# A change to a kernel

A Trainium2 kernel in raw Bass. Each change is traced through the code before it is run; then its result is given, and at the end why.

## The inputs

From the reference program:

~~~python
D_MODEL = 1024
BATCH = 1
SEQ = 256
DEPTH = 2
CTX_LEN = 256
GRID_W = 64
N_MOD = 9
NORM_EPS = 1e-6
D_FF = 2816
ATTN_HEADS = 8
ATTN_KV_HEADS = 2
ATTN_GROUP = ATTN_HEADS // ATTN_KV_HEADS
ATTN_HEAD_DIM = 128
WINDOW = 128
ATTN_BLOCK = 128
ROPE_THETA = 10000.0
GLA_HEADS = 4
GLA_KEY_DIM = 128
GLA_VALUE_DIM = 256
GLA_GATE_RANK = 16
GLA_GATE_TEMP = 16.0
GLA_CHUNK = 64
ATTN_Q_W = ATTN_HEADS * ATTN_HEAD_DIM
ATTN_KV_W = ATTN_KV_HEADS * ATTN_HEAD_DIM
GLA_K_W = GLA_HEADS * GLA_KEY_DIM
GLA_V_W = GLA_HEADS * GLA_VALUE_DIM
CTX_SIDE_COLS = (ATTN_KV_W, ATTN_KV_W, GLA_K_W, GLA_V_W, GLA_GATE_RANK, GLA_GATE_RANK)
QUERY_SIDE_COLS = (ATTN_Q_W, GLA_K_W, GLA_V_W, D_MODEL, D_MODEL)
N_CTX_SIDE = sum(CTX_SIDE_COLS)
IN_COLS = N_CTX_SIDE + sum(QUERY_SIDE_COLS)
kernel_name = 'hybrid_flow_backbone_block'
_drawn_inputs = setup_inputs
def setup_inputs(seed: int = 0) -> dict:
    key = jax.random.key(seed)
    ks = jax.random.split(key, 24)
    f32 = jnp.float32
    def nrm(k, shape, scale):
        return jax.random.normal(k, shape, f32) * scale
    return {
        'x': nrm(ks[0], (BATCH, SEQ, D_MODEL), 1.0),
        'c': nrm(ks[1], (BATCH, D_MODEL), 1.0),
        'ctx': nrm(ks[2], (BATCH, CTX_LEN, D_MODEL), 1.0),
        'c_ctx': nrm(ks[3], (D_MODEL,), 1.0),
        'w_mod': nrm(ks[4], (DEPTH, D_MODEL, N_MOD * D_MODEL), 0.5 * D_MODEL ** -0.5),
        'b_mod': nrm(ks[5], (DEPTH, N_MOD * D_MODEL), 0.02),
        'norm_w': 1.0 + nrm(ks[6], (DEPTH, 3, D_MODEL), 0.02),
        'ffn1_w13': nrm(ks[7], (DEPTH, D_MODEL, 2 * D_FF), D_MODEL ** -0.5),
        'ffn1_w2': nrm(ks[8], (DEPTH, D_FF, D_MODEL), D_FF ** -0.5),
        'ffn2_w13': nrm(ks[9], (DEPTH, D_MODEL, 2 * D_FF), D_MODEL ** -0.5),
        'ffn2_w2': nrm(ks[10], (DEPTH, D_FF, D_MODEL), D_FF ** -0.5),
        'w_in': nrm(ks[11], (DEPTH, D_MODEL, IN_COLS), D_MODEL ** -0.5),
        'q_norm_w': 1.0 + nrm(ks[12], (DEPTH, ATTN_HEAD_DIM), 0.02),
        'k_norm_w': 1.0 + nrm(ks[13], (DEPTH, ATTN_HEAD_DIM), 0.02),
        'attn_sink': nrm(ks[14], (DEPTH, ATTN_HEADS), 0.5),
        'gla_gate_w_fwd': nrm(ks[15], (DEPTH, GLA_GATE_RANK, GLA_K_W), GLA_GATE_RANK ** -0.5),
        'gla_gate_b_fwd': nrm(ks[16], (DEPTH, GLA_K_W), 0.1),
        'gla_gate_w_bwd': nrm(ks[17], (DEPTH, GLA_GATE_RANK, GLA_K_W), GLA_GATE_RANK ** -0.5),
        'gla_gate_b_bwd': nrm(ks[18], (DEPTH, GLA_K_W), 0.1),
        'gla_norm_w': 1.0 + nrm(ks[19], (DEPTH, GLA_VALUE_DIM), 0.02),
        'w_branch_attn': nrm(ks[20], (DEPTH, ATTN_Q_W, D_MODEL), ATTN_Q_W ** -0.5),
        'w_branch_gla': nrm(ks[21], (DEPTH, GLA_V_W, D_MODEL), GLA_V_W ** -0.5),
        'w_out': nrm(ks[22], (DEPTH, D_MODEL, D_MODEL), D_MODEL ** -0.5),
    }
def setup_inputs(seed=0):
    import zlib
    import numpy as np
    out = dict(_drawn_inputs(seed))
    spreads = {}
    factors = {'norm_w': 6.308,
     'q_norm_w': 8.0,
     'k_norm_w': 8.0,
     'attn_sink': 8.0,
     'gla_gate_w_fwd': 2.927,
     'gla_gate_b_fwd': 8.0,
     'gla_gate_w_bwd': 2.771,
     'gla_gate_b_bwd': 8.0,
     'gla_norm_w': 8.0}
    for name, (base, spread) in spreads.items():
        noise = np.random.default_rng([zlib.crc32(name.encode()), seed]).standard_normal(out[name].shape)
        drawn = base * np.exp(spread * noise) if base else spread * noise
        out[name] = jnp.asarray(drawn.astype(out[name].dtype))
    for name, factor in factors.items():
        out[name] = (out[name] * factor).astype(out[name].dtype)
    return out
~~~

## The kernel

This version passes the check below. Parts that the changes do not touch are left out, as marked.

~~~python
from contextlib import ExitStack
import numpy as np
import concourse.bass as bass
import concourse.mybir as mybir
F32 = mybir.dt.float32
F32R = mybir.dt.float32r
U8 = mybir.dt.uint8
ALU = mybir.AluOpType
ACT = mybir.ActivationFunctionType
AX = mybir.AxisListType
P = 128
D = 1024
LN_EXP = "natural_log_exp_and_others"
KT = D // P
S = 256
T2 = 2 * S
NTB = T2 // P
DEPTH = 2
N_MOD = 9
EPS = 1e-6
D_FF = 2816
# ... lines 22 to 31 left out
UW = 256
UN = KT * UW
# ... lines 34 to 62 left out
START = schedule()
# ... lines 64 to 80 left out
def hybrid_backbone(nc, a, out):
    ctx = ExitStack()
    with ctx:
        def sb(name, shape, dt=F32, stack=ctx):
            return stack.enter_context(nc.sbuf_tensor(name, shape, dt))
        def sem(name):
            return ctx.enter_context(nc.semaphore(name))
        PS = ctx.enter_context(nc.psum_tensor("PS", [P, 8, 512], F32))
        xT = sb("xT", [P, KT, T2])
        hH = sb("hH", [P, KT, T2], F32R)
        hL = sb("hL", [P, KT, T2], F32R)
        raw = sb("raw", [P, 2, UN])
        WH = sb("WH", [P, 2, UN], F32R)
        WL = sb("WL", [P, 2, UN], F32R)
# ... lines 95 to 102 left out
        ident = sb("ident", [P, P])
# ... lines 104 to 121 left out
        with ExitStack() as r:
            xin = sb("xin", [P, NTB, D], stack=r)
            rows = sb("rows", [P, 4, P], stack=r)
# ... lines 125 to 132 left out
        with ExitStack() as r:
# ... lines 134 to 148 left out
            with ExitStack() as r2:
# ... lines 150 to 155 left out
                with ExitStack() as r3:
                    lrT = sb("lrT", [P, T2], F32R, stack=r3)
                    gkq = sb("gkq", [P, 2, 2, T2], stack=r3)
                    gvn = sb("gvn", [P, NTB, DV], stack=r3)
# ... lines 160 to 165 left out
                    st = sb("st", [P, 6, DV], stack=r3)
                    dec = sb("dec", [P, 2, NTB], stack=r3)
        const_in = sem("const_in")
# ... lines 169 to 174 stand in the diff
        gw_zero = sem("gw_zero")
        gw_hi = sem("gw_hi")
        gw_lo = sem("gw_lo")
# ... lines 178 to 180 left out
        raw_in = [sem("raw_in0"), sem("raw_in1")]
        hi_ready = sem("hi_ready")
        lo_ready = sem("lo_ready")
        half_done = sem("half_done")
        y_done = sem("y_done")
        out_half = sem("out_half")
        vec_t = sem("vec_t")
        vec_ready = sem("vec_ready")
        cond_silu = sem("cond_silu")
# ... lines 190 to 202 left out
        x_t = sem("x_t")
        x_ready = sem("x_ready")
# ... lines 205 to 218 left out
        h_hi = sem("h_hi")
        h_ready = sem("h_ready")
# ... lines 221 to 223 left out
        gate_in = [sem("gate_in0"), sem("gate_in1")]
# ... lines 225 to 242 left out
        ident_in = sem("ident_in")
# ... lines 244 to 296 left out
        w13_d = [a[w][l].rearrange("(k p) c -> p k c", p=P) for l in range(DEPTH) for w in ("ffn1_w13", "ffn2_w13")]
# ... lines 298 to 301 left out
        def half(t, par, e, rows):
            if rows:
                return t[:, par, e * UN // 2:(e + 1) * UN // 2]
            return t[:, par, :].rearrange("p (k e c) -> p e k c", k=KT, e=2)[:, e]
# ... lines 306 to 343 left out
            return t[:, par, :].rearrange("p (k c) -> p k c", k=KT)[:, :, 2 * RANK * at:2 * RANK * (at + count)]
        def conditions(v):
            return range(1 if v >= X_ONLY else 2)
# ... lines 347 to 353 stand in the diff
        def norm_tokens(n):
            return T2 if n < 5 else S
        def halves(n):
            cs = range(norm_tokens(n) // S)
            return [(kt, c) for kt in range(FULL[n]) for c in cs] + [(kt, c) for c in cs for kt in range(FULL[n], KT)]
        def half_at(n, kt, c):
            return sum(len(halves(m)) for m in range(n)) + halves(n).index((kt, c)) + 1
        def adds_c(n):
            return (ADDED - 1) * (n - n // 3)
# ... lines 363 to 368 stand in the diff
            l, j = divmod(n, 3)
            u = START[("attn_proj", l)] if j == 1 else START[("ffn_in", 2 * l + j // 2)]
            return u, u + 1
        PAIR_OF = {START[("ffn_in", k)] + f: (f % 2, GROUPS * k + f // 2 + 1) for k in range(2 * DEPTH) for f in range(FT)}
# ... lines 373 to 382 stand in the diff
                dst = raw[:, n % 2, :].rearrange("p (k c) -> p k c", k=shape)
                sp.dma_start(dst, view).then_inc(raw_in[n % 2], 16)
            def load_pair(n, f, view):
                if n >= 2:
                    sp.wait_ge(lo_ready, 2 * n - 2)
                dst = raw[:, n % 2, :].rearrange("p (k e c) -> p e k c", k=KT, e=2)
                sp.dma_start(dst[:, 0], view[:, :, f * P:(f + 1) * P]).then_inc(raw_in[n % 2], 16)
                sp.dma_start(dst[:, 1], view[:, :, D_FF + f * P:D_FF + (f + 1) * P]).then_inc(gate_in[f % 2], 16)
            def load_first(kt, part):
                src = a["w_mod"][0][kt * P:(kt + 1) * P, 0:MW].rearrange("p (v e c) -> p e v c", v=2, e=2)[:, part]
                sp.dma_start(first_view(kt, part), src).then_inc(mfirst_in[part][kt], 16)
            def load_mod(p):
                (l, j), kt = divmod(FIRST_MODS + p // KT, N_MOD), p % KT
                if p == KT * (MODS_IN_FFN[1][0] - FIRST_MODS):
                    sp.wait_ge(br_done, 2 * KT)
                if p == KT * (LAST_MOD - FIRST_MODS):
                    sp.wait_ge(br_done, 4 * KT)
                if p < 2:
                    sp.wait_ge(mod_mm, p + 1)
# ... lines 402 to 413 stand in the diff
            for dst, name in ((swap, "c_swap"), (ropeC, "c_cos"), (ropeS, "c_sin"), (amask, "c_amask")):
                sp.dma_start(dst[:], a[name]).then_inc(const_in, 16)
            def load_gates(l):
                sp.wait_ge(gw_zero, l + 1)
                sp.dma_start(gw_raw[0:RANK, 0, :], a["gla_gate_w_fwd"][l]).then_inc(gw_in, 16)
                sp.dma_start(gw_raw[RANK:2 * RANK, 1, :], a["gla_gate_w_bwd"][l]).then_inc(gw_in, 16)
            for k in range(2 * DEPTH):
                l = k // 2
                if k % 2 == 1:
                    n = START[("attn_proj", l)]
                    cols = [COL["av"], COL["ak"]] + [COL["aq"] + j * UW for j in range(4)]
# ... lines 425 to 434 left out
                    sp.wait_ge(lo_ready, 2 * n - 2)
                    sp.dma_start(low_rank(raw, n % 2), win_d[l][:, :, COL["lr"]:COL["lr"] + 2 * RANK]).then_inc(raw_in[n % 2], 16)
# ... lines 437 to 459 left out
                for f in range(FT + 2):
# ... lines 461 to 465 left out
                    if k == 3 and f == 3:
                        sp.wait_ge(m_ready, DEPTH * KT)
# ... lines 468 to 474 left out
            for b in range(4):
                tok, own = b // 2, slice(b % 2 * 512, (b % 2 + 1) * 512)
                sp.wait_ge(out_ready, b + 1)
                sp.dma_start(out[0][tok * P:(tok + 1) * P, own], xout[:, tok, own]).then_inc(out_in_dram, 16)
            sp.wait_ge(out_in_dram, 16 * 4)
        @block.gpsimd
        def _(pool):
# ... lines 482 to 484 left out
            def diffs(l, q):
# ... lines 486 to 493 left out
                for v, m in enumerate(LEVELS):
# ... lines 495 to 506 left out
                    nc.gpsimd.tensor_tensor(ov[:, 1, :, 0, :], bv[:, 1, :, 0, :], bm, ALU.subtract).then_inc(lv_diff, 1)
# ... lines 508 to 514 left out
            for l in range(DEPTH):
# ... lines 516 to 518 left out
                nc.gpsimd.memset(gw_raw[:], 0.0).then_inc(gw_zero, 1)
                add_squares(3 * l + 1)
                for h in range(GH):
# ... lines 522 to 527 stand in the diff
            act.dma_start(rows[0:48, 3, :], a["norm_w"].rearrange("l j (r p) -> (l j r) p", p=P)).then_inc(rows_in, 16)
            for at, name in ((Q_NORM, "q_norm_w"), (K_NORM, "k_norm_w"), (BIAS_F, "gla_gate_b_fwd"),
                             (BIAS_B, "gla_gate_b_bwd"), (GLA_NORM, "gla_norm_w")):
                src = a[name].rearrange("l (r p) -> (l r) p", p=P)
                act.dma_start(rows[64 + at:64 + at + src.shape[0], 3, :], src).then_inc(rows_in, 16)
            def prep(n, rows=False, only=None):
                if n >= N_UNITS:
                    return
                act.wait_ge(raw_in[n % 2], (n // 2 + 1) * 16)
                if n >= 2:
                    act.wait_ge(half_done, 2 * n - 2)
                for e in range(2) if only is None else (only,):
                    if e and n in PAIR_OF:
# ... lines 541 to 547 stand in the diff
            act.wait_ge(eps_ready, 1)
            def square(n, kt, c=None):
                a0, a1 = (0, norm_tokens(n)) if c is None else (c * S, (c + 1) * S)
                act.wait_ge(x_ready, half_at(n, kt, a1 // S - 1))
                nc.scalar.activation(sq[:, kt, a0:a1], xT[:, kt, a0:a1], ACT.Square).then_inc(sq_done, (a1 - a0) // S)
            def norm(n):
                l, j = divmod(n, 3)
# ... lines 555 to 562 stand in the diff
                    if j != 2:
                        for kt in range(WAIT_C[n]):
                            square(n, kt, 1)
                def log(c):
                    own = slice(c * S, (c + 1) * S)
                    act.wait_ge(ss_done, 2 * n + c + 1)
                    nc.scalar.activation(rstd[:, own], PS[:, sum_bank(n, c), own], ACT.Ln, bias=epsc[:, 0:1], scale=1.0 / D).then_inc(ln_done, 1)
                def root(c):
                    own = slice(c * S, (c + 1) * S)
                    act.wait_ge(ln_done, 2 * n + c + 1)
                    nc.scalar.activation(rstd[:, own], rstd[:, own], ACT.Exp, scale=-0.5).then_inc(rstd_done, 1)
                def high(kt, c):
                    own = slice(c * S, (c + 1) * S)
                    shift = mod[:, (N_MOD * l + 3 * j) * KT + kt, c:c + 1]
                    if n == 0:
                        act.wait_ge(xn_done, first_at(kt, c))
                        nc.scalar.copy(hH[:, kt, own], sq[:, kt, own]).then_inc(h_hi, 1)
                        return
                    act.wait_ge(xn_done, norm_at(n, kt, c))
# ... lines 582 to 596 stand in the diff
                    return
                for kt in range(KT):
                    high(kt, 0)
                    if n and two and kt == 0:
                        square(n, WAIT_C[n], 1)
# ... lines 602 to 604 left out
                if n:
                    prep(second, only=0)
                    for kt in range(WAIT_C[n] + 1, KT):
                        square(n, kt, 1)
# ... lines 609 to 613 left out
            def ffn(k):
# ... lines 615 to 617 left out
                for i in range(GROUPS):
# ... lines 619 to 621 left out
                    act.wait_ge(half_done, 2 * (u + 1))
# ... lines 623 to 626 left out
                    if k == 3 and i in (1, 2):
                        act.wait_ge(out_t, i)
                        nc.scalar.copy(x_tok[i - 1], PS[:, 2 + 2 * i:4 + 2 * i, :].rearrange("p a (b c) -> p (a b) c", b=2)).then_inc(xtok_done, 1)
                    act.wait_ge(half_done, 2 * (u + 2))
                    nc.scalar.activation(sg[:, 1, 0:T], PS[:, 1, 0:T], ACT.Silu).then_inc(silu_done, 1)
                    act.wait_ge(gated_b, g + 1)
                    nc.scalar.copy(hidH[:, 2 * i:2 * i + 2, 0:T], sg[:, :, 0:T]).then_inc(hid_hi, 1)
# ... lines 634 to 638 left out
            def attn_proj(l):
                n = START[("attn_proj", l)]
                act.wait_ge(half_done, 2 * (n + 1))
                for b in (0, 2):
                    nc.scalar.copy(vH[:, b:b + 2, :], PS[:, 2 * b:2 * b + 2, 0:UW]).then_inc(v_hi, 1)
                def squares(j):
                    act.wait_ge(half_done, 2 * (n + j + 1))
# ... lines 646 to 658 left out
                def split(j):
                    for e, (t, T) in enumerate(qk_tiles(l, j)):
                        act.wait_ge(qk_rot, t + 1)
                        dst = kH[:, e, 0:T] if j == 1 else actH[:, 2 * (j - 2) + e, 0:T]
                        nc.scalar.copy(dst, qn[:, e, 0:T]).then_inc(qk_hi, 1)
# ... lines 664 to 684 left out
            def exps(l, i):
                A0, (kv, qb) = set0[l], SETS[l][i]
                k0, nkb = keys(qb)
# ... lines 688 to 695 left out
            def attention(l):
# ... lines 697 to 707 left out
                for i, (kv, qb) in enumerate(sets):
                    k0, nkb = keys(qb)
# ... lines 710 to 772 left out
            def gla_head(l, h, n):
# ... lines 774 to 847 left out
                act.wait_ge(half_done, 2 * (n + 4))
# ... lines 849 to 859 left out
            def gla(l):
# ... lines 861 to 863 left out
                for pr in range(2):
                    for z in range(2):
# ... lines 866 to 874 left out
                        act.wait_ge(half_done, 2 * (u + 1))
# ... lines 876 to 903 left out
        def _(dve):
            def prep(n, rows=False, only=None):
                if n >= N_UNITS:
                    return
                for e in range(2) if only is None else (only,):
# ... lines 909 to 923 stand in the diff
                if first and p:
                    dve.wait_ge(mod_turned, p // KT)
# ... lines 926 to 959 left out
            def first_scaled(c, k0, k1):
                own = slice(c * S, (c + 1) * S)
                dve.wait_ge(ss_done, c + 1)
                dve.wait_ge(rstd_done, c + 1)
                for kt in range(k0, k1):
                    nc.vector.tensor_tensor(sq[:, kt, own], xT[:, kt, own], rstd[:, own], ALU.mult).then_inc(xr_done, 1)
            def first_norm(c, part):
                own = slice(c * S, (c + 1) * S)
                dve.wait_ge(coef_ready, part + 1)
                dve.wait_ge(xr_done, FIRST_SCALED[part][c])
# ... lines 970 to 972 left out
                def low(kt):
                    dve.wait_ge(h_hi, first_at(kt, c))
# ... lines 975 to 983 stand in the diff
                if v > FIRST_MODS:
                    dve.wait_ge(mod_sum, v - FIRST_MODS)
# ... lines 986 to 991 left out
            def mod_columns(v):
                dve.wait_ge(mod_sum, v - 1)
                own = slice(KT * v, KT * (v + 1))
                for g in range(P // 32):
                    lanes = slice(32 * g, 32 * g + 32)
                    if v >= X_ONLY:
                        total = PS[lanes, 5, 0:32].rearrange("p (k g) -> p k g", g=4)[:, :, g].unsqueeze(2).to_broadcast([32, KT, 2])
                    else:
# ... lines 1000 to 1019 stand in the diff
                return mod[:, (N_MOD * l + j) * KT:(N_MOD * l + j + 1) * KT, :]
            def norm_coefs(n):
                l, j = divmod(n, 3)
# ... lines 1023 to 1025 left out
            def norm(n):
# ... lines 1027 to 1029 left out
                def scaled(kt, c):
                    own = slice(c * S, (c + 1) * S)
                    nc.vector.scalar_tensor_tensor(sq[:, kt, own], xT[:, kt, own], coefA[:, kt, c:c + 1], rstd[:, own],
                                                   ALU.mult, ALU.mult).then_inc(xn_done, 1)
                def low(kt, c):
                    own = slice(c * S, (c + 1) * S)
                    dve.wait_ge(h_hi, norm_at(n, kt, c))
                    nc.vector.scalar_tensor_tensor(hL[:, kt, own], sq[:, kt, own], shift[:, kt, c:c + 1],
                                                   hH[:, kt, own].bitcast(F32), ALU.add, ALU.subtract).then_inc(h_ready, 1)
# ... lines 1039 to 1065 left out
            def residual(n, kt, c):
                m = n - 1
                dve.wait_ge(coefg_ready, n)
                if m % 3 == 1:
                    u = START[("out", m // 3)]
                    if kt < FULL[n] or norm_tokens(n) == S:
                        dve.wait_ge(half_done, 2 * u + kt + 1)
                    elif (kt, c) == halves(n)[-1]:
                        dve.wait_ge(half_done, 2 * u + KT)
                    else:
                        dve.wait_ge(out_half, 2 * c + kt - FULL[n] + 1)
                else:
                    k = 2 * (m // 3) + m % 3 // 2
                    at = kt if kt < FULL[n] else kt + c * (KT - FULL[n])
                    if (kt, c) == halves(n)[-1]:
                        dve.wait_ge(half_done, 2 * START[("ffn_out", k)] + 2 * GROUPS)
                    else:
                        dve.wait_ge(y_done, (2 * KT - FULL[1] - 1) * k + at + 1)
                own = slice(c * S, (c + 1) * S)
                nc.vector.scalar_tensor_tensor(xT[:, kt, own], PS[:, kt, own], coefG[:, kt, c:c + 1], xT[:, kt, own],
                                               ALU.mult, ALU.add).then_inc(x_ready, 1)
# ... lines 1087 to 1095 left out
                n, steps, ends = START[("ffn_in", k)], mod_steps(k), mod_ends(k)
# ... lines 1097 to 1144 left out
            def attn_proj(l):
# ... lines 1146 to 1172 left out
                def low(j):
                    for e, (t, T) in enumerate(qk_tiles(l, j)):
                        dve.wait_ge(qk_hi, t + 1)
                        hi = kH[:, e, 0:T] if j == 1 else actH[:, 2 * (j - 2) + e, 0:T]
                        lo = kL[:, e, 0:T] if j == 1 else actL[:, 2 * (j - 2) + e, 0:T]
# ... lines 1178 to 1200 left out
            def maxima(l, i):
                A0, (kv, qb) = set0[l], SETS[l][i]
                k0, nkb = keys(qb)
# ... lines 1204 to 1219 left out
            def scale(l, i):
                A0, (kv, qb) = set0[l], SETS[l][i]
                k0, nkb = keys(qb)
# ... lines 1223 to 1232 left out
            def attention(l):
# ... lines 1234 to 1245 left out
                for i, (kv, qb) in enumerate(sets):
                    k0, nkb = keys(qb)
# ... lines 1248 to 1491 left out
        def _(pe):
            mm = nc.tensor.matmul
            def mm3(o, wh, wl, ah, al, start, stop, rest=False):
                mm(o, wh, ah, start=start, stop=False, skip_group_check=rest)
                mm(o, wh, al, start=False, stop=False, skip_group_check=rest)
                return mm(o, wl, ah, start=False, stop=stop, skip_group_check=rest)
            def weights(par):
                return (WH[:, par, :].rearrange("p (k c) -> p k c", k=KT), WL[:, par, :].rearrange("p (k c) -> p k c", k=KT))
            def unit_cols(n, bank, rh, rl, T, tiles=2, step=1, between=None):
                wh, wl = weights(n % 2)
                for m in range(tiles):
# ... lines 1503 to 1514 left out
                    ins.then_inc(half_done, 3 - tiles)
                    if between and m == 0 and tiles == 2:
                        between.pop(0)()
            def tile_cols(n, m, bank, rh, rl, T, k0=0, k1=KT):
                wh, wl = weights(n % 2)
                cols, o = slice(m * P, (m + 1) * P), PS[:, bank, 0:T]
                if k0 == 0:
                    pe.wait_ge(hi_ready, 2 * n + m + 1)
# ... lines 1523 to 1525 left out
                if k0 == 0:
                    pe.wait_ge(lo_ready, 2 * n + m + 1)
                for kt in range(k0, k1):
                    ins = mm(o, wl[:, kt, cols], rh[:, kt, 0:T], start=False, stop=kt == KT - 1)
                if k1 == KT:
                    ins.then_inc(half_done, 1)
            def cols_high(n, kt, c, bank, step=1):
                wh, wl = weights(n % 2)
# ... lines 1534 to 1538 left out
            def cols_low(n, kt, c, end, bank, step=1):
                wh, own = weights(n % 2)[0], slice(c * S, (c + 1) * S)
                for m in range(2):
                    ins = mm(PS[:, bank + m * step, own], wh[:, kt, m * P:(m + 1) * P], hL[:, kt, own], start=False, stop=kt == KT - 1)
                    if end:
                        ins.then_inc(half_done, 1)
            def rows_high(n, kt, c):
                wh, wl = weights(n % 2)
# ... lines 1547 to 1550 left out
            def rows_low(n, kt, c, end):
                wh = weights(n % 2)[0]
                for b in (2 * c, 2 * c + 1):
                    ins = mm(PS[:, (0, 1, 4, 5)[b], 0:UW], hL[:, kt, b * P:(b + 1) * P], wh[:, kt, :], start=False, stop=kt == KT - 1)
                if end:
                    ins.then_inc(half_done, 2)
            def first_two(norm, high, low, bank, way):
                n, cs = next_units(norm)[0], norm_tokens(norm) // S
                wh, wl = weights((n + 1) % 2)
                pe.wait_ge(lo_ready, 2 * n + 2)
                for c in range(cs):
                    own = slice(c * S, (c + 1) * S)
                    for kt in range(KT):
                        pe.wait_ge(h_hi, norm_at(norm, kt, c))
                        high(n, kt, c)
                        if kt:
                            pe.wait_ge(h_ready, norm_at(norm, kt - 1, c))
                            low(n, kt - 1, c, False)
                    pe.wait_ge(h_ready, norm_at(norm, KT - 1, c))
                    low(n, KT - 1, c, c == cs - 1)
                    for m in range(2):
                        cols, o = slice(m * P, (m + 1) * P), PS[:, bank + m * way, own]
                        pe.wait_ge(hi_ready, 2 * n + 2 + m + 1)
                        for kt in range(KT):
                            mm(o, wh[:, kt, cols], hH[:, kt, own], start=kt == 0, stop=False)
                            mm(o, wh[:, kt, cols], hL[:, kt, own], start=False, stop=False)
                        pe.wait_ge(lo_ready, 2 * n + 2 + m + 1)
                        for kt in range(KT):
                            ins = mm(o, wl[:, kt, cols], hH[:, kt, own], start=False, stop=kt == KT - 1)
                        if c == cs - 1:
# ... lines 1581 to 1643 stand in the diff
                for b in range(NTB):
                    o = PS[:, bank + b // 2, b % 2 * UW:b % 2 * UW + UW]
                    for kt in range(KT):
                        mm(o, hH[:, kt, b * P:(b + 1) * P], wh[:, kt, :], start=kt == 0, stop=False)
                        mm(o, hL[:, kt, b * P:(b + 1) * P], wh[:, kt, :], start=False, stop=False)
                    if b == 0:
                        pe.wait_ge(lo_ready, 2 * n + 2)
                    for kt in range(KT):
                        ins = mm(o, hH[:, kt, b * P:(b + 1) * P], wl[:, kt, :], start=False, stop=kt == KT - 1)
                    if between and b < NTB - 1:
                        between.pop(0)()
                ins.then_inc(half_done, 2)
# ... lines 1656 to 1666 left out
            def first_turn(part):
                if part == 0:
                    pe.wait_ge(first_row, 1)
                else:
                    pe.wait_ge(mod_row, 1)
                    pe.wait_ge(mod_done, 1)
                for q in (2 * part, 2 * part + 1):
                    ins = nc.tensor.transpose(PS[:, 5, q * P:(q + 1) * P], mrow[:, q * P:(q + 1) * P], ident[:])
                ins.then_inc(mod_t if part else first_t, 1)
# ... lines 1676 to 1684 left out
                for e in range(2):
                    ins = mm(PS[:, 4 + e, :], ones[:], mod_sums(0)[:, e * 512:(e + 1) * 512], start=True, stop=True)
                ins.then_inc(mod_sum, 1)
# ... lines 1688 to 1706 stand in the diff
                    pe.wait_ge(x_ready, half_at(n, sum_bank(n, c), norm_tokens(n) // S - 1))
                few = (KT - 2, KT - 1, 0) if c else (0, KT - 2, KT - 1)
                first, last = (0, KT - 1) if tiles else (few[0], few[-1])
                for kt in tiles or few:
                    if n and kt == 0 and c and FULL[n] == 0:
# ... lines 1712 to 1714 left out
                    else:
                        pe.wait_ge(sq_done, half_at(n, kt, c))
                    ins = mm(PS[:, sum_bank(n, c), own], ones[:], sq[:, kt, own], start=kt == first, stop=kt == last)
# ... lines 1718 to 1728 stand in the diff
            def ffn(k):
                T, g0 = tokens(k), GROUPS * k
                n, ends = START[("ffn_in", k)], mod_ends(k)
                if k == 0:
# ... lines 1733 to 1744 left out
                def down(g, e, m, a0=0, a1=T):
                    f = 2 * g + e
                    wh = WH[:, (n + g) % 2, :].rearrange("p (k c) -> p k c", k=2)
                    wl = WL[:, (n + g) % 2, :].rearrange("p (k c) -> p k c", k=2)
                    return mm3(PS[:, m, a0:a1], wh[:, e, m * P:(m + 1) * P], wl[:, e, m * P:(m + 1) * P],
                               hidH[:, f, a0:a1], hidL[:, f, a0:a1], f == 0, f == FT - 1, a0 > 0)
                def down_rows(g, e, b):
                    f, tok, own = 2 * g + e, slice(b // 2 * P, (b // 2 + 1) * P), slice(b % 2 * 512, (b % 2 + 1) * 512)
                    wh = WH[:, (n + g) % 2, :].rearrange("p (k c) -> p k c", k=2)[:, e, own]
                    wl = WL[:, (n + g) % 2, :].rearrange("p (k c) -> p k c", k=2)[:, e, own]
# ... lines 1755 to 1757 left out
                if k == 3:
                    pe.wait_ge(mod_done, MODS)
                    for g in range(GROUPS - 1):
                        pe.wait_ge(hid_lo, g0 + g + 1)
                        for e in range(2):
                            pe.wait_ge(lo_ready, 2 * (n + g) + e + 1)
                            for b in range(4):
                                ins = down_rows(g, e, b)
                            ins.then_inc(half_done, 1)
                    g = GROUPS - 1
                    pe.wait_ge(hid_lo, g0 + g + 1)
                    pe.wait_ge(lo_ready, 2 * (n + g) + 2)
# ... lines 1770 to 1775 left out
                for e in range(2):
                    pe.wait_ge(lo_ready, 2 * n + e + 1)
# ... lines 1778 to 1791 left out
                ins.then_inc(half_done, 2)
# ... lines 1793 to 1820 left out
            def scores(l, i):
                A0, (kv, qb) = set0[l], SETS[l][i]
                k0, nkb = keys(qb)
# ... lines 1824 to 1872 left out
            def attention(l):
# ... lines 1874 to 1881 left out
                def values(i, blocks):
                    kv, qb = sets[i]
                    k0, nkb = keys(qb)
# ... lines 1885 to 1922 left out
            def rank_cols(l, k0, k1):
                n = START[("gla_proj", l)]
                both, wh = low_rank(WH, n % 2, 0, 2), low_rank(WH, n % 2)
# ... lines 1926 to 2066 left out
            def out_proj(l):
                T = qtokens(l)
                n = START[("out", l)]
                wh, wl = weights(n % 2)
# ... lines 2071 to 2105 left out
                wh, wl = weights(u % 2)
# ... lines 2107 to 2132 left out
def shape_constants():
    p = np.arange(P)
    tok = np.arange(S)
    half, quarter = P // 2, P // 4
# ... lines 2137 to 2161 left out
~~~

## The check

Each version is built for the chip and then run in the instruction-level simulator with its race detector on. The run must end, and the outputs must be finite and agree with the reference within bounds. A version can fail by a data race, a semaphore race, a deadlock, NaN or inf, wrong values, a read of memory that it has not written, or a refusal by the build. The simulator fills memory that was never written with NaN and refuses most reads of bytes that still belong to an earlier tile.

## Change 1, to the kernel above

~~~diff
--- before.py
+++ after.py
@@ -169,6 +169,11 @@
         ones_in = sem("ones_in")
         mfirst_in = [[sem(f"mfirst_in{e}{i}") for i in range(KT)] for e in range(2)]
         x_in = sem("x_in")
+        ctx_in = sem("ctx_in")
+        cond_in = sem("cond_in")
+        cond_t = sem("cond_t")
+        first_hi = sem("first_hi")
+        first_lo = sem("first_lo")
         rows_in = sem("rows_in")
         sink_in = sem("sink_in")
         gw_in = sem("gw_in")
@@ -347,7 +352,7 @@
         def mod_sums(c):
             return mraw[:, 1, c * D:(c + 1) * D]
         ADDED = 6
-        FULL = [KT, 0, 6, 0, 0, 0, 0]
+        FULL = [0, 0, 6, 0, 0, 0, 0]
         WAIT_C = [None, 4, 6, 4, 4, None]
         def sum_bank(n, c):
             return (6 if n == 0 else 4) if c else 0
@@ -363,6 +368,10 @@
         def norm_at(n, kt, c):
             return KT * (2 * n + c) + kt + 1
         HALF = KT // 2
+        def first_raw(u, e, kh):
+            return raw[:, e, :].rearrange("p (k f c) -> p f k c", k=KT, f=2)[:, u, kh * HALF:(kh + 1) * HALF]
+        def first_cols(t, u, e, kh):
+            return half(t, u, e, False)[:, kh * HALF:(kh + 1) * HALF]
         def first_at(kt, c):
             return KT * (kt // HALF) + HALF * c + kt % HALF + 1
         def next_units(n):
@@ -373,10 +382,8 @@
         block = ctx.enter_context(nc.Block())
         @block.sync
         def _(sp):
-            sp.dma_start(rows[0:16, 2, :], a["cond_rows"]).then_inc(rows_in, 16)
-            sp.dma_start(ident[:], a["c_ident"]).then_inc(ident_in, 16)
             sp.dma_start(xin[:, 0:2, :], a["x"][0].rearrange("(t p) d -> p t d", p=P)).then_inc(x_in, 16)
-            sp.dma_start(xin[:, 2:4, :], a["ctx"][0].rearrange("(t p) d -> p t d", p=P)).then_inc(x_in, 16)
+            sp.dma_start(xin[:, 2:4, :], a["ctx"][0].rearrange("(t p) d -> p t d", p=P)).then_inc(ctx_in, 16)
             def load(n, view, shape=KT):
                 if n >= 2:
                     sp.wait_ge(lo_ready, 2 * n - 2)
@@ -402,12 +409,16 @@
                 else:
                     sp.wait_ge(mod_acc, 2 * (p - 1))
                 sp.dma_start(mod_buf(p), a["w_mod"][l][kt * P:(kt + 1) * P, j * D:(j + 1) * D]).then_inc(mraw_in[p % 2], 16)
+            def load_first_weights(kh):
+                for e, landed in ((0, raw_in[kh]), (1, gate_in[kh])):
+                    dst = raw[:, e, :].rearrange("p (k c) -> p k c", k=KT)[:, kh * HALF:(kh + 1) * HALF]
+                    sp.dma_start(dst, w13_d[0][:, kh * HALF:(kh + 1) * HALF, e * D_FF:e * D_FF + UW]).then_inc(landed, 16)
             for kt in range(KT):
                 load_first(kt, 0)
-            for f in range(2):
-                load_pair(START[("ffn_in", 0)] + f, f, w13_d[0])
+            load_first_weights(0)
             for kt in range(KT):
                 load_first(kt, 1)
+            load_first_weights(1)
             sp.dma_start(lmask_f[:], a["c_lmask"]).then_inc(lmask_in, 16)
             sp.dma_start(fold[:], a["c_fold"]).then_inc(fold_in, 16)
             sp.dma_start(negsink[:], a["attn_sink"].rearrange("l h -> (l h)").partition_broadcast(P)).then_inc(sink_in, 16)
@@ -522,6 +533,8 @@
                     diffs(l, GH * l + h)
         @block.scalar
         def _(act):
+            act.dma_start(ident[:], a["c_ident"]).then_inc(ident_in, 16)
+            act.dma_start(rows[0:16, 2, :], a["cond_rows"]).then_inc(cond_in, 16)
             act.dma_start(ones[:], a["c_ones"]).then_inc(ones_in, 16)
             act.dma_start(rows[0:72, 0, :], a["b_mod"][0].rearrange("(r p) -> r p", p=P)).then_inc(rows_in, 16)
             act.dma_start(rows[0:72, 1, :], a["b_mod"][1].rearrange("(r p) -> r p", p=P)).then_inc(rows_in, 16)
@@ -541,7 +554,7 @@
                         f, count = PAIR_OF[n]
                         act.wait_ge(gate_in[f], 16 * count)
                     nc.scalar.copy(half(WH, n % 2, e, rows), half(raw, n % 2, e, rows)).then_inc(hi_ready, 1)
-            act.wait_ge(vec_t, 3)
+            act.wait_ge(cond_t, 1)
             act.wait_ge(cst_zero, 1)
             nc.scalar.activation(cst[:, :, 0:2].rearrange("p k c -> p c k"), PS[:, 7, 0:16].rearrange("p (c k) -> p c k", c=2),
                                  ACT.Silu).then_inc(cond_silu, 1)
@@ -555,8 +568,9 @@
                 second, two = next_units(n)[1], norm_tokens(n) == T2
                 nc.scalar.preload_act_table_set(LN_EXP)
                 if n == 0:
-                    for kt in range(KT):
-                        square(n, kt)
+                    for c in range(2):
+                        for kt in range(KT):
+                            square(n, kt, c)
                 else:
                     for kt in range(KT - 2 if j == 2 else 0, KT):
                         square(n, kt, 0)
@@ -582,15 +596,23 @@
                     nc.scalar.activation(hH[:, kt, own], sq[:, kt, own], ACT.Identity, bias=shift).then_inc(h_hi, 1)
                 log(0)
                 root(0)
+                def first_cast(u, e, kh):
+                    act.wait_ge(gate_in[kh] if e else raw_in[kh], 16)
+                    nc.scalar.copy(first_cols(WH, u, e, kh), first_raw(u, e, kh)).then_inc(hi_ready if kh else first_hi, 1)
                 if n == 0:
-                    prep(0)
+                    for u in range(2):
+                        first_cast(u, 0, 0)
                     for kt in range(HALF):
                         high(kt, 0)
-                    prep(1)
+                    for u in range(2):
+                        first_cast(u, 1, 0)
                     log(1)
                     root(1)
                     for kt in range(HALF):
                         high(kt, 1)
+                    for e in range(2):
+                        for u in range(2):
+                            first_cast(u, e, 1)
                     for c in range(2):
                         for kt in range(HALF, KT):
                             high(kt, c)
@@ -909,15 +931,17 @@
                     dve.wait_ge(hi_ready, 2 * n + e + 1)
                     nc.vector.tensor_tensor(half(WL, n % 2, e, rows), half(raw, n % 2, e, rows),
                                             half(WH, n % 2, e, rows).bitcast(F32), ALU.subtract).then_inc(lo_ready, 1)
+            for c in range(2):
+                own = slice(c * S, (c + 1) * S)
+                for kt in range(KT):
+                    dve.wait_ge(x_t, c * KT + kt + 1)
+                    nc.vector.tensor_copy(xT[:, kt, own], PS[:, kt, own]).then_inc(x_ready, 1)
             dve.wait_ge(vec_t, 1)
             nc.vector.tensor_copy(bmodT[:, 0:72], PS[:, 5, 0:72])
             nc.vector.tensor_copy(bmodT[:, 72:144], PS[:, 5, 128:200])
             dve.wait_ge(vec_t, 2)
             nc.vector.tensor_copy(nwT[:], PS[:, 6, 0:48])
             nc.vector.tensor_copy(vecT[:], PS[:, 6, 64:88]).then_inc(vec_ready, 1)
-            for kt in range(KT):
-                dve.wait_ge(x_t, kt + 1)
-                nc.vector.tensor_copy(xT[:, kt, :], PS[:, kt, :]).then_inc(x_ready, 2)
             def mod_part(p):
                 first = p % KT == 0
                 dve.wait_ge(mraw_in[p % 2], 16 * (p // 2 + 1))
@@ -975,9 +999,15 @@
                     nc.vector.tensor_tensor(hL[:, kt, own], sq[:, kt, own], hH[:, kt, own].bitcast(F32), ALU.subtract).then_inc(h_ready, 1)
                 for kt in range(part * HALF, (part + 1) * HALF):
                     whole(kt)
+                if part == c == 0:
+                    first_rest(1, 0, 0)
                 for kt in range(part * HALF, (part + 1) * HALF):
                     low(kt)
-            FIRST_SCALED = [[KT, KT + HALF], [2 * KT, 2 * KT]]
+            def first_rest(u, e, kh):
+                dve.wait_ge(hi_ready if kh else first_hi, 2 * e + u + 1)
+                nc.vector.tensor_tensor(first_cols(WL, u, e, kh), first_raw(u, e, kh), first_cols(WH, u, e, kh).bitcast(F32),
+                                        ALU.subtract).then_inc(lo_ready if kh else first_lo, 1)
+            FIRST_SCALED = [[HALF, KT], [KT + HALF, 2 * KT]]
             def mod_fold(v):
                 n = 32 * len(conditions(v))
                 dve.wait_ge(mod_acc, 2 * KT * (v - 1))
@@ -1000,20 +1030,25 @@
                         total = PS[lanes, 5, 0:64].rearrange("p (c k g) -> p k c g", c=2, g=4)[:, :, :, g]
                     ins = nc.vector.tensor_tensor(mod[lanes, own, :], total, bmodT[lanes, own].unsqueeze(2).to_broadcast([32, KT, 2]), ALU.add)
                 ins.then_inc(mod_done, 1)
-            first_scaled(0, 0, KT)
+            first_scaled(0, 0, HALF)
             first_rows(0)
-            prep(0, only=0)
+            first_rest(0, 0, 0)
             first_columns(0)
             first_coefs(0)
             first_norm(0, 0)
-            prep(0, only=1)
-            prep(1)
+            first_rest(0, 1, 0)
+            first_rest(1, 1, 0)
             first_scaled(1, 0, HALF)
             first_norm(1, 0)
-            first_scaled(1, HALF, KT)
+            for c in range(2):
+                first_scaled(c, HALF, KT)
+            first_rest(0, 0, 1)
+            first_rest(1, 0, 1)
             first_rows(1)
             first_columns(1)
             first_coefs(1)
+            first_rest(0, 1, 1)
+            first_rest(1, 1, 1)
             for c in range(2):
                 first_norm(c, 1)
             def modcol(l, j):
@@ -1581,63 +1616,40 @@
                             ins.then_inc(half_done, 1)
                         elif norm and m == 0:
                             sums(norm, 1)
-            def first_tile(part, c, u, m, k0=0, k1=HALF):
-                wh, wl = weights(u)
-                own, o = slice(c * S, (c + 1) * S), PS[:, 2 + u - 2 * m, c * S:(c + 1) * S]
-                if part == c == k0 == 0:
-                    pe.wait_ge(lo_ready, 2 * u + m + 1)
-                for kt in range(part * HALF + k0, part * HALF + k1):
-                    if u == m == 0:
-                        pe.wait_ge(h_ready, first_at(kt, c))
-                    ins = mm3(o, wh[:, kt, m * P:(m + 1) * P], wl[:, kt, m * P:(m + 1) * P],
-                              hH[:, kt, own], hL[:, kt, own], kt == 0 and c == 0, kt == KT - 1, c > 0)
+            def first_group(part, c, tiles, between=None):
+                kts = range(part * HALF, (part + 1) * HALF)
+                hi, lo = (hi_ready, lo_ready) if part else (first_hi, first_lo)
+                def sweep(u, m, w, h, start=False, stop=False):
+                    own = slice(c * S, (c + 1) * S)
+                    for kt in kts:
+                        pe.wait_ge(h_ready if h is hL else h_hi, first_at(kt, c))
+                        ins = mm(PS[:, 2 + u - 2 * m, own], weights(u)[w][:, kt, m * P:(m + 1) * P], h[:, kt, own],
+                                 start=start and kt == 0, stop=stop and kt == KT - 1, skip_group_check=c > 0)
+                    return ins
+                for u, m in tiles:
+                    pe.wait_ge(hi, 2 * m + u + 1)
+                    sweep(u, m, 0, hH, start=c == 0)
+                if between:
+                    between()
+                for u, m in tiles:
+                    pe.wait_ge(lo, 2 * m + u + 1)
+                    sweep(u, m, 1, hH)
+                for u, m in tiles:
+                    ins = sweep(u, m, 0, hL, stop=True)
                 if part and c:
-                    ins.then_inc(half_done, 1)
-            def first_pair(part, c, u):
-                wh, wl = weights(u)
-                own, kts = slice(c * S, (c + 1) * S), range(part * HALF, (part + 1) * HALF)
-                def product(m, kt, w, h, start=False, stop=False):
-                    return mm(PS[:, 2 + u - 2 * m, own], w[:, kt, m * P:(m + 1) * P], h[:, kt, own], start=start, stop=stop,
-                              skip_group_check=c > 0)
-                for m in range(2):
-                    if part == c == 0:
-                        pe.wait_ge(hi_ready, 2 * u + m + 1)
-                    for kt in kts:
-                        if u == m == 0:
-                            pe.wait_ge(h_hi, first_at(kt, c))
-                        product(m, kt, wh, hH, kt == 0 and c == 0)
-                if part == c == 0:
-                    pe.wait_ge(lo_ready, 2 * u + 1)
-                for kt in kts:
-                    product(0, kt, wl, hH)
-                for m in range(2):
-                    for kt in kts:
-                        if u == m == 0:
-                            pe.wait_ge(h_ready, first_at(kt, c))
-                        ins = product(m, kt, wh, hL, stop=m == 0 and kt == KT - 1)
-                    if part and c and m == 0:
-                        ins.then_inc(half_done, 1)
-                if part == c == 0:
-                    pe.wait_ge(lo_ready, 2 * u + 2)
-                for kt in kts:
-                    ins = product(1, kt, wl, hH, stop=kt == KT - 1)
-                if part and c:
-                    ins.then_inc(half_done, 1)
+                    ins.then_inc(half_done, 2)
             def first_units():
-                for u in range(2):
-                    first_pair(0, 0, u)
-                first_pair(0, 1, 0)
+                first_group(0, 0, [(0, 0), (1, 0)])
+                first_group(0, 0, [(0, 1), (1, 1)])
                 for kt in range(HALF):
                     first_piece(kt, 1)
-                first_tile(0, 1, 1, 0)
+                first_group(0, 1, [(0, 0), (1, 0)])
                 for kt in range(HALF, KT):
                     first_piece(kt, 1)
-                first_tile(0, 1, 1, 1, 0, 2)
-                first_turn(1)
-                first_tile(0, 1, 1, 1, 2, HALF)
+                first_group(0, 1, [(0, 1), (1, 1)], between=lambda: first_turn(1))
                 for c in range(2):
                     for u in range(2):
-                        first_pair(1, c, u)
+                        first_group(1, c, [(u, 0), (u, 1)])
             def unit_rows(n, bank, between=None):
                 pe.wait_ge(hi_ready, 2 * n + 2)
                 wh, wl = weights(n % 2)
@@ -1688,19 +1700,18 @@
             def nothing():
                 pass
             pe.wait_ge(ident_in, 16)
-            pe.wait_ge(rows_in, 16 * 9)
-            nc.tensor.transpose(PS[:, 5, 0:72], rows[0:72, 0, :], ident[0:72, 0:72])
-            nc.tensor.transpose(PS[:, 5, 128:200], rows[0:72, 1, :], ident[0:72, 0:72]).then_inc(vec_t, 1)
-            nc.tensor.transpose(PS[:, 6, 0:48], rows[0:48, 3, :], ident[0:48, 0:48])
-            nc.tensor.transpose(PS[:, 6, 64:88], rows[64:88, 3, :], ident[64:88, 64:88]).then_inc(vec_t, 1)
-            nc.tensor.transpose(PS[:, 7, 0:16], rows[0:16, 2, :], ident[0:16, 0:16]).then_inc(vec_t, 1)
-            pe.wait_ge(x_in, 32)
-            pe.wait_ge(vec_ready, 1)
-            pe.wait_ge(cond_silu, 1)
-            for kt in range(KT):
-                for t in range(NTB):
-                    ins = nc.tensor.transpose(PS[:, kt, t * P:(t + 1) * P], xin[:, t, kt * P:(kt + 1) * P], ident[:])
-                ins.then_inc(x_t, 1)
+            pe.wait_ge(cond_in, 16)
+            nc.tensor.transpose(PS[:, 7, 0:16], rows[0:16, 2, :], ident[0:16, 0:16]).then_inc(cond_t, 1)
+            for c in range(2):
+                pe.wait_ge(ctx_in if c else x_in, 16)
+                for kt in range(KT):
+                    if c == 0 and kt == KT - 1:
+                        pe.wait_ge(cond_silu, 1)
+                    if c:
+                        pe.wait_ge(x_ready, kt + 1)
+                    for t in (2 * c, 2 * c + 1):
+                        ins = nc.tensor.transpose(PS[:, kt, t * P:(t + 1) * P], xin[:, t, kt * P:(kt + 1) * P], ident[:])
+                    ins.then_inc(x_t, 1)
             def sums(n, c, tiles=None):
                 own = slice(c * S, (c + 1) * S)
                 if n:
@@ -1718,11 +1729,17 @@
                 if kt == last:
                     ins.then_inc(ss_done, 1)
             pe.wait_ge(ones_in, 16)
-            pe.wait_ge(x_ready, 2)
+            pe.wait_ge(x_ready, KT + 1)
             sums(0, 0, range(KT))
             pe.wait_ge(x_ready, 2 * KT)
+            pe.wait_ge(rows_in, 16 * 8)
+            nc.tensor.transpose(PS[:, 5, 0:72], rows[0:72, 0, :], ident[0:72, 0:72])
+            nc.tensor.transpose(PS[:, 5, 128:200], rows[0:72, 1, :], ident[0:72, 0:72]).then_inc(vec_t, 1)
+            nc.tensor.transpose(PS[:, 6, 0:48], rows[0:48, 3, :], ident[0:48, 0:48])
+            nc.tensor.transpose(PS[:, 6, 64:88], rows[64:88, 3, :], ident[64:88, 64:88]).then_inc(vec_t, 1)
             for kt in range(KT):
                 first_piece(kt, 0)
+            pe.wait_ge(vec_ready, 1)
             sums(0, 1, range(2))
             first_turn(0)
             sums(0, 1, range(2, KT))
~~~

### Trace

1. Hunks in order.
 - Semaphores `ctx_in`, `cond_in`, `cond_t`, `first_hi`, `first_lo` are added.
 - `FULL[0]` goes from KT to 0, which alters `halves(0)` and `half_at(0,..)`.
 - Views `first_raw` (on `raw`) and `first_cols` (on WH/WL) are added.
 - SP: the cond and ident loads leave; the context half of `xin` signals `ctx_in`.
 - SP: `load_first_weights(kh)` replaces two `load_pair` calls, using `raw_in[kh]` and `gate_in[kh]`.
 - ACT queue: loads of ident and cond rows are added.
 - ACT: silu waits `cond_t`; norm 0 squares by half; `first_cast` replaces `prep(0)`, `prep(1)`.
 - DVE: x copies go by half and before the vector copies; `first_rest` replaces `prep`; `FIRST_SCALED` and the start order change.
 - PE: `first_group` replaces `first_tile`/`first_pair` (banks 0 to 3); the opening transposes are reordered (banks 0 to 7).

2. Do the new weight views hold the right columns? The load writes `raw[:, e, :]` as k × 256 from columns `e * D_FF:e * D_FF + UW`. `first_raw(u,e,kh)` splits the 256 into f=2 of 128 and picks f=u, so unit 0 gets columns 0:128 and unit 1 gets 128:256 of each side. `load_pair` gave f*128 on each side. The destination `half(WH,u,e,False)[:, kh*4:kh*4+4]` is [128,4,128], as is the source. Both operands are SBUF fp32-sized, legal for ACT copy and for the DVE subtract. The layouts agree.

3. DMA counts. After both calls `raw_in[0]`, `raw_in[1]`, `gate_in[0]`, `gate_in[1]` each hold 16, as two `load_pair` calls gave. Each 16 comes from one DMA. `first_cast` waits `gate_in[kh] if e else raw_in[kh]` at 16, the same pairing as `for e, landed in ((0, raw_in[kh]), (1, gate_in[kh]))`. Unit 2 expects `raw_in[0]` 32 and, by PAIR_OF, `gate_in[0]` 16*2. These match.

4. When may unit 2 overwrite `raw[:,0]`? Its load waits `lo_ready` 2. The `lo_ready` increments now come from kh=1 only: (0,0,1), (1,0,1), (0,1,1), (1,1,1). Value 2 means both e=0 kh=1 subtracts are done; `first_rest(0,0,0)` and `(1,0,0)` stand earlier on the in-order DVE queue, and each followed its ACT cast through `first_hi`/`hi_ready`. All readers of `raw[:,0]` are done. Unit 3 waits 4, which covers `raw[:,1]`. The swapped layout (slot by side instead of by unit) fits these thresholds.

5. Semaphore positions. ACT casts kh=0: (0,e0), (1,e0), then after `high(0..3,0)` (0,e1), (1,e1), giving `first_hi` = 2e+u+1. DVE waits exactly that, in order (0,0), (1,0) inside `first_norm(0,0)`, (0,1), (1,1). PE waits `2 * m + u + 1`. For kh=1 ACT loops e outside u, and DVE issues (0,0), (1,0), (0,1), (1,1). All agree; totals end at 4, so unit 2's waits of 5 and above continue rightly.

6. `half_done`: `first_group(1,1,[(0,0),(0,1)])` adds 2, then unit 1 adds 2. ACT's rewrite of WH[:,0] waits 2, which follows unit 0's last product; unit 1's waits 4. Silu at 2 reads bank 0 while PE is on banks 3 and 1. Clean.

7. x path. With FULL[0]=0, `half_at(0,kt,c)` = 8c+kt+1. DVE increments `x_ready` one at a time in that order, 16 in all, and ACT's squares increment `sq_done` likewise. Total 16 equals the old 8*2, so later norms are unshifted. PE half 1 writes bank kt after `x_ready` kt+1, when DVE has read half 0 of that bank; the x_t values 1..8, 9..16 match `c * KT + kt + 1`. Bank 7, read by silu, is written at kt=7 only after `cond_silu`.

8. `sums(0,0)` writes bank 0. It waits `x_ready` 9: DVE has copied half 1 of bank 0. Each product waits `sq_done` kt+1. The vector transposes write banks 5 and 6 after `x_ready` 16. `rows_in` 8: two b_mod, norm_w and five vectors make 8, so the 16*8 is a full count. DVE reads banks 5 and 6; bank 6 is next written by `sums(0,1)` and bank 5 by `first_turn(0)`, both after `vec_ready`.

9. Could `first_piece(kt, 0)`, now ahead of the `vec_ready` wait, touch bank 5 or 6 while DVE copies from them? Its body is left out. Bank 6 is unlikely: `sums(0,1,range(2))` could run there while DVE reads the pieces. For bank 5, `first_turn(1)` carries its own `mod_done` wait, which suggests pieces live elsewhere, though the printed lines do not settle it. Banks 4 and 7 would be free after `x_ready` 16. This remains a risk, not a finding.

10. DVE start. `first_scaled(0,0,4)` waits `ss_done` 1, so PE's reads of sq half 0 are done; xr_done 4 = FIRST_SCALED[0][0]. `first_scaled(1,0,4)` gives 8 = KT; the last two give 12 and 16, matching `[KT + HALF, 2 * KT]`. `first_at` order in xn, h_hi and h_ready is part, c, kt on both engines.

11. Cycle hunt. ACT `log(0)` needs `ss_done` 1 from PE, which needs squares and `x_ready` 9, DVE's copy of half 1 of bank 0. DVE then reaches `first_columns(0)`, needing `first_turn(0)`, which waits `first_row` from the earlier `first_rows(0)`. `first_rest(0,0,0)` between them needs `first_hi` 1, cast by ACT before any `high`. ACT `log(1)` needs `sums(0,1)` finished, issued before `first_units`. `first_rest(0,0,1)` needs `hi_ready` 1, after ACT's `high(0..3,1)`, fed by `first_norm(1,0)`. `first_turn(1)` sits after the hi sweeps of tiles (0,1), (1,1), which need only `first_hi` 3 and 4 and h_hi 5..8; DVE reaches `first_rows(1)` without it. DVE's `low` for c=1 precedes that too. The weight loads have no waits. No cycle closes.

12. Accumulation. Start is true only for c=0, kt=0, wh×hH (part 1 has kt≥4). The PSUM page of the Trainium skill says the first matmul clears the whole bank's bits, so half 1's first product overwrites, and nothing restarts banks 0 to 3 later. Three products (wh·hH, wl·hH, wh·hL) occur for each kt, c, tile. Bank 0's old sum was read by `log(0)` before h_hi could rise.

13. Does `rows` or `xin` now outlive its region? `rows` is read later than before, and overlays written early are behind left-out waits. The visible early FFN writers depend on `half_done`, long after those transposes.

14. Forecast: no printed line gives a fault. The riskiest new access is unit 2's load over `raw[:,0]` in its changed layout, closed by `sp.wait_ge(lo_ready, 2 * n - 2)` with the e-outer order. A residual chance lies in the unseen `first_piece` bank and overlay waits, which would show as a race. A pass is expected.

Verdict before the run: it passes the check (chance of passing: 85 in 100).

### Result

The version passed the check. It also gave the right result on a Trainium2 chip.

## Why change 1 passed

A near version failed with a data race:

~~~text
PsumBankConflict: PSUM bank conflict (core 0): PE WRITE(PS) and the earlier DVE READ(PS) both use PSUM bank 0, partitions 0-31, and nothing orders them: the earlier instruction is DVE instruction #1 and engine PE is only synchronized with DVE instructions through #0.
Prior Instruction I-3921 : DVE TensorCopy wait:S[x_t]>=1 out=[dt.float32@xT_set:[[4096, 128], [1, 256]]] in=[dt.float32@PS_set:[[4096, 128], [1, 256]]]  update:S[x_ready]++1
[cut]
~~~

From that version to this one:

~~~diff
--- before.py
+++ after.py
@@ -1708,4 +1708,6 @@
                     if c == 0 and kt == KT - 1:
                         pe.wait_ge(cond_silu, 1)
+                    if c:
+                        pe.wait_ge(x_ready, kt + 1)
                     for t in (2 * c, 2 * c + 1):
                         ins = nc.tensor.transpose(PS[:, kt, t * P:(t + 1) * P], xin[:, t, kt * P:(kt + 1) * P], ident[:])
@@ -1728,4 +1730,5 @@
                     ins.then_inc(ss_done, 1)
             pe.wait_ge(ones_in, 16)
+            pe.wait_ge(x_ready, KT + 1)
             sums(0, 0, range(KT))
             pe.wait_ge(x_ready, 2 * KT)
@@ -1737,6 +1740,6 @@
             for kt in range(KT):
                 first_piece(kt, 0)
+            pe.wait_ge(vec_ready, 1)
             sums(0, 1, range(2))
-            pe.wait_ge(vec_ready, 1)
             first_turn(0)
             sums(0, 1, range(2, KT))
~~~

The change splits the token transposes by half. PE now returns to bank kt with `for t in (2 * c, 2 * c + 1)` while DVE may still be reading half 0 there through `nc.vector.tensor_copy(xT[:, kt, own], PS[:, kt, own])`. The columns differ, but the bank and quadrants are the same. `pe.wait_ge(x_ready, kt + 1)` orders the two: DVE increments once per copy, so kt+1 covers half 0 of bank kt. Before the change each bank took all four transposes before its single `x_t` increment, so PE made no second pass.

The near version lacks that line. Its message names a PE write in bank 0 and the DVE read waiting `S[x_t]>=1` with 256 columns, which is the copy for c=0, kt=0. The writer is likely the c=1, kt=0 transpose; the message does not print it. The two other differences close the same kind of gap: `pe.wait_ge(x_ready, KT + 1)` holds `sums(0, 0, range(KT))` off bank 0 until half 1 is copied, and the earlier `vec_ready` wait holds `sums(0, 1, range(2))` off bank 6 while DVE copies from it into `nwT` and `vecT`. Removing either alone is not run.

The rule comes from the message and from the PSUM page of the Trainium skill, which says to guard by bank and quadrant, reads included.

The trace in hindsight. The forecast was right. Step 7 decided it, matching the x_ready value kt+1 to the half 0 copy of bank kt; step 8 added x_ready 9 for bank 0 and `vec_ready` for bank 6. Step 14 named the `raw[:,0]` reload as the riskiest access, but the near version's run points to the bank return of step 7. Step 9 left the bank used by `first_piece` open and step 13 the overlays of `rows` and `xin`; both rested on left-out lines. Step 6's bank 0 for the silu is also not in a printed line. The pass shows no race in the simulator there, and the chip run gave the right values; neither shows the unseen lines themselves.

To carry over. When a change splits filling and draining of PSUM banks into passes over column halves, check before each return of TensorE to a bank that a wait covers VectorE's last read of that bank, even where the columns are disjoint. Recount the semaphore value for the new increment order.
